# A change to a kernel

A Trainium2 kernel in Tile. Each change is traced through the code before it is run; then its result is given, and at the end why.

## The inputs

From the reference program:

~~~python
D_MODEL = 1024
BATCH = 1
SEQ = 512
DEPTH = 2
HEAD_DIM = 64
ROT_DIM = HEAD_DIM // 4
ROPE_THETA = 500000.0
DIFF_HEADS = 4
DIFF_VDIM = 2 * HEAD_DIM
DIFF_QK_WIDTH = DIFF_HEADS * 2 * HEAD_DIM
DIFF_V_WIDTH = DIFF_HEADS * DIFF_VDIM
DIL_HEADS = 8
DIL_WIDTH = DIL_HEADS * HEAD_DIM
DIL_PATTERNS = ((128, 1), (512, 4), (2048, 16))
RNN_WIDTH = D_MODEL
LRU_BLOCKS = 16
LRU_BLOCK = RNN_WIDTH // LRU_BLOCKS
LRU_C = 8.0
CONV_WIDTH = 4
N_BRANCHES = 3
Q_BLOCK = 128
MEM_TOKENS = 256
XATTN_HEADS = 4
XATTN_HEAD_DIM = D_MODEL // XATTN_HEADS
FFN_HIDDEN = -(-8 * D_MODEL // (3 * 256)) * 256
DEEPNORM_ALPHA = (2 * DEPTH) ** 0.25
DEEPNORM_BETA = (8 * DEPTH) ** -0.25
LN_EPS = 1e-5
IN_SPLITS = (DIFF_QK_WIDTH, DIFF_QK_WIDTH, DIFF_V_WIDTH, RNN_WIDTH, RNN_WIDTH,
             DIL_WIDTH, DIL_WIDTH, DIL_WIDTH, N_BRANCHES * D_MODEL)
IN_WIDTH = sum(IN_SPLITS)
kernel_name = "hybrid_diffattn_rglru_dilated_deepnorm"
_drawn_inputs = setup_inputs
def setup_inputs(seed: int = 0) -> dict:
    key = jax.random.key(seed)
    ks = iter(jax.random.split(key, 32))
    nrm = lambda shape, scale: jax.random.normal(next(ks), shape, jnp.float32) * scale
    L, D = DEPTH, D_MODEL
    u = jax.random.uniform(next(ks), (L, RNN_WIDTH), jnp.float32, minval=0.9, maxval=0.999)
    p = u ** (1.0 / LRU_C)
    lru_lambda = jnp.log(p) - jnp.log1p(-p)
    return {
        "x": nrm((BATCH, SEQ, D), 1.0),
        "mem": nrm((BATCH, MEM_TOKENS, D), 1.0),
        "w_in": nrm((L, D, IN_WIDTH), D ** -0.5),
        "lam_qk": nrm((L, 4, HEAD_DIM), 0.1),
        "diff_subln": 1.0 + nrm((L, DIFF_VDIM), 0.05),
        "conv_w": nrm((L, CONV_WIDTH, RNN_WIDTH), CONV_WIDTH ** -0.5),
        "conv_b": nrm((L, RNN_WIDTH), 0.01),
        "gate_w": nrm((L, 2, LRU_BLOCKS, LRU_BLOCK, LRU_BLOCK), LRU_BLOCK ** -0.5),
        "gate_b": nrm((L, 2, RNN_WIDTH), 0.01),
        "lru_lambda": lru_lambda,
        "w_br_a": nrm((L, DIFF_V_WIDTH, D), DIFF_V_WIDTH ** -0.5),
        "w_br_b": nrm((L, RNN_WIDTH, D), RNN_WIDTH ** -0.5),
        "w_br_c": nrm((L, DIL_WIDTH, D), DIL_WIDTH ** -0.5),
        "w_out": nrm((L, D, D), D ** -0.5 * DEEPNORM_BETA),
        "ln1_g": 1.0 + nrm((L, D), 0.02),
        "ln1_b": nrm((L, D), 0.02),
        "xq": nrm((L, D, D), D ** -0.5),
        "xkv": nrm((L, D, 2 * D), D ** -0.5),
        "xo": nrm((L, D, D), D ** -0.5 * DEEPNORM_BETA),
        "ln2_g": 1.0 + nrm((L, D), 0.02),
        "ln2_b": nrm((L, D), 0.02),
        "w_up": nrm((L, D, 2 * FFN_HIDDEN), D ** -0.5),
        "w_down": nrm((L, FFN_HIDDEN, D), FFN_HIDDEN ** -0.5 * DEEPNORM_BETA),
        "ln3_g": 1.0 + nrm((L, D), 0.02),
        "ln3_b": nrm((L, D), 0.02),
    }
def setup_inputs(seed=0):
    import zlib
    import numpy as np
    out = dict(_drawn_inputs(seed))
    spreads = {}
    factors = {'diff_subln': 5.267, 'conv_b': 6.954, 'gate_b': 64.0}
    for name, (base, spread) in spreads.items():
        noise = np.random.default_rng([zlib.crc32(name.encode()), seed]).standard_normal(out[name].shape)
        drawn = base * np.exp(spread * noise) if base else spread * noise
        out[name] = __import__('jax').numpy.asarray(drawn.astype(out[name].dtype))
    for name, factor in factors.items():
        out[name] = (out[name] * factor).astype(out[name].dtype)
    return out
~~~

## The kernel

This version passes the check below.

~~~python
import math
from contextlib import ExitStack
import numpy as np
import concourse.bass as bass
import concourse.tile as tile
from concourse import mybir
from concourse.masks import make_identity
from concourse._compat import with_exitstack
F32 = mybir.dt.float32
F32R = mybir.dt.float32r
AF = mybir.ActivationFunctionType
ALU = mybir.AluOpType
AX = mybir.AxisListType
P = 128
D = 1024
S = 512
L = 2
MEM = 256
HID = 2816
NT = S // P
KT = D // P
ALPHA = (2 * L) ** 0.25
LN_EPS = 1e-5
COEF = 0.5 / ALPHA
EPS_LN = LN_EPS / (ALPHA * ALPHA)
GROUPS = ((0, 12), (12, 10))
OFF_AQ, OFF_AK, OFF_AV, OFF_RX, OFF_RG, OFF_CQ, OFF_CK, OFF_CV, OFF_GL = (
    0, 512, 1024, 1536, 2560, 3584, 4096, 4608, 5120)
NEG = -1.0e30
NCOLS = 65
class Step:
    def __init__(self, kind, chunks, **kw):
        self.kind = kind
        self.chunks = chunks
        self.act = None
        self.post = None
        self.pre = None
        self.need = ()
        self.pairs = 3
        self.__dict__.update(kw)
def make_program():
    chunks, steps = [], []
    def ch(name, l, k0, nk, c0, nc_):
        chunks.append((name, l, k0, nk, c0, nc_))
        return len(chunks) - 1
    def tile_step(name, l, c0, act, post, n0=0, n1=S, **kw):
        c = ch(name, l, 0, KT, c0, P)
        st = Step("a", [c], act=act, post=post, nk=KT, ncol=P, off=0, n0=n0, n1=n1, **kw)
        steps.append(st)
        return st
    def group(name, l, k0, nk, c0, act, post, pairs, tokens=NT, needs=None, pre=None):
        cs = [ch(name, l, k0 + 2 * k, 2, c0, 512) for k in range(nk // 2)]
        for t in range(tokens):
            st = Step("b", cs, act=act, post=post + (t,), t=t, pairs=pairs)
            if needs:
                st.need = tuple(n.format(t=t) for n in needs)
            if pre and t == 0:
                st.pre = pre
            steps.append(st)
    for l in range(L):
        def a_heads(h0, h1):
            for h in range(h0, h1):
                tile_step("w_in", l, OFF_AQ + P * h, "x", ("rope", l, "A", h, 0), pairs=6)
                tile_step("w_in", l, OFF_AK + P * h, "x", ("rope", l, "A", h, 1), pairs=6)
        if l == 0:
            a_heads(0, 2)
            group("w_in", l, 0, KT, OFF_AV, "x", ("v", l, "A"), 6)
            a_heads(2, 4)
        else:
            group("w_in", l, 0, KT, OFF_AV, "x", ("v", l, "A"), 6,
                  needs=("x%d_3_{t}" % (l - 1),))
            a_heads(0, 4)
        def c_pair(u):
            tile_step("w_in", l, OFF_CQ + P * u, "x", ("rope", l, "C", u, 0))
            tile_step("w_in", l, OFF_CK + P * u, "x", ("rope", l, "C", u, 1))
        def gates(br, *ns):
            for n in ns:
                tile_step("w_in", l, OFF_GL + {"A": 0, "B": D, "C": 2 * D}[br] + P * n, "x",
                          ("gate", l, br, n))
        def project(br, n):
            c = ch({"A": "w_br_a", "C": "w_br_c"}[br], l, 0, 4, P * n, 2 * P)
            for m in (0, 1):
                steps.append(Step("a", [c], act="o" + br, post=("merge", l, br, n + m), nk=4,
                                  ncol=2 * P, off=P * m, n0=0, n1=S, need=("o%s%d" % (br, l),)))
        group("w_in", l, 0, KT, OFF_CV, "x", ("v", l, "C"), 6)
        gates("A", *range(KT))
        c_pair(0)
        gates("C", 0)
        c_pair(1)
        project("A", 0)
        project("A", 2)
        c_pair(2)
        project("A", 4)
        project("A", 6)
        c_pair(3)
        for n in range(KT):
            st = tile_step("w_in", l, OFF_RX + P * n, "x", ("rx", l, n))
            if n == 0:
                st.pre = ("gw", l)
            tile_step("w_in", l, OFF_RG + P * n, "x", ("rg", l, n))
            if n < KT - 1:
                gates("C", n + 1)
            if n in (3, 4, 5, 7):
                project("C", {3: 0, 4: 2, 5: 4, 7: 6}[n])
        for n in range(KT):
            tile_step("w_in", l, OFF_GL + D + P * n, "x", ("gate", l, "B", n))
        for n in range(KT):
            tile_step("w_br_b", l, P * n, "oB", ("merge", l, "B", n), need=("oB%d" % l,),
                      pre=("mem", l) if n == 5 else None)
        for kt in range(2):
            tile_step("xkv", l, P * kt, "mem", ("memk", l, kt), n0=0, n1=MEM, pairs=5)
        for h in range(2):
            group("w_out", l, 0, KT, 512 * h, "m", ("ln", l, 1, h), 5,
                  needs=("m%d" % l,))
        for kt in range(2, KT):
            tile_step("xkv", l, P * kt, "mem", ("memk", l, kt), n0=0, n1=MEM, pairs=5)
        group("xkv", l, 0, KT, D, "mem", ("memv", l, 0), 6, tokens=2)
        for kt in range(KT):
            tile_step("xq", l, P * kt, "x", ("xq", l, kt), pairs=4,
                      need=tuple("x%d_1_%d" % (l, t) for t in range(NT)))
        group("xkv", l, 0, KT, D + 512, "mem", ("memv", l, 1), 5, tokens=2)
        for h in range(2):
            group("xo", l, 0, KT, 512 * h, "ox", ("ln", l, 2, h), 6,
                  needs=("ox%d_{t}" % l,))
        for gi, (j0, nj) in enumerate(GROUPS):
            if gi == 0:
                cs = [ch("w_up", l, 0, KT, HID * (i % 2) + P * (i // 2), P) for i in range(4)]
                for hf in range(2):
                    for i in range(4):
                        steps.append(Step(
                            "a", [cs[i]], act="x", nk=KT, ncol=P, off=0,
                            n0=256 * hf, n1=256 * hf + 256, bank="up%d" % i,
                            post=("up", l, i // 2, i % 2) if hf else None, pairs=6,
                            need=("x%d_2_%d" % (l, 2 * hf), "x%d_2_%d" % (l, 2 * hf + 1))))
            for j in range(j0 + (2 if gi == 0 else 0), j0 + nj):
                tile_step("w_up", l, P * j, "x", ("up", l, j, 0), pairs=6)
                tile_step("w_up", l, HID + P * j, "x", ("up", l, j, 1), pairs=6)
            for h in range(2):
                group("w_down", l, j0, nj, 512 * h, "h",
                      ("ln", l, 3, h) if gi else ("acc", l, h), 7)
    return chunks, steps
@with_exitstack
def kernel_body(
    ctx: ExitStack,
    tc: tile.TileContext,
    x_in: bass.AP,
    xT_in: bass.AP,
    memT_in: bass.AP,
    wts: bass.AP,
    cols_in: bass.AP,
    gw_in: bass.AP,
    lam_in: bass.AP,
    lnp_in: bass.AP,
    tabs_in: bass.AP,
    out: bass.AP,
):
    nc = tc.nc
    chunks, steps = make_program()
    NCH = len(chunks)
    cp = ctx.enter_context(tc.tile_pool(name="cp", bufs=1))
    big = ctx.enter_context(tc.tile_pool(name="big", bufs=1))
    psp = ctx.enter_context(tc.tile_pool(name="psp", bufs=1, space=bass.MemoryType.PSUM))
    ctx.enter_context(tc.manual_schedule())
    count = [0]
    def nm(s):
        count[0] += 1
        return "%s_%d" % (s, count[0])
    def a4(s, shape, dt=F32):
        return big.tile([P] + shape, dt, tag="a4", name=nm(s), bufs=37)
    def t2(s, width=S):
        return big.tile([P, width], F32, tag="t2", name=nm(s), bufs=16)
    def t2r(s):
        return big.tile([P, S], F32R, tag="t2", name=nm(s), bufs=16)
    def small(s):
        return big.tile([P, 16], F32, tag="sm", name=nm(s), bufs=24)
    def bank(s="ps"):
        return psp.tile([P, 512], F32, tag="bank", name=nm(s), bufs=8)
    def f(ap):
        return ap.bitcast(F32)
    V, A, G, T = nc.vector, nc.scalar, nc.gpsimd, nc.tensor
    def const(s, shape):
        return cp.tile([P] + shape, F32, tag=s, name=s)
    x_res = [const("x%d" % t, [D]) for t in range(NT)]
    tabs = const("tabs", [4, S])
    ropeC, ropeS, maskA, maskC = (tabs[:, i, :] for i in range(4))
    ident = const("ident", [P])
    cols = const("cols", [L, NCOLS])
    hb = const("hb", [L, 16])
    sp4 = const("sp4", [L, KT])
    nsp4 = const("nsp4", [L, KT])
    gain = const("gain", [L])
    neglam = const("neglam", [L])
    expo = const("expo", [1])
    def conv_w(l, k, n):
        return cols[:, l, k * 8 + n:k * 8 + n + 1]
    def conv_b(l, n):
        return cols[:, l, 32 + n:33 + n]
    last_use = [0] * NCH
    first_use = [None] * NCH
    for s, st in enumerate(steps):
        for c in st.chunks:
            last_use[c] = s
            if first_use[c] is None:
                first_use[c] = s
    raws, hi, lo = {}, {}, {}
    ptr = {"raw": 0, "split": 0}
    RAW_AHEAD = 3
    def load_raw():
        c = ptr["raw"]
        if c >= NCH:
            return
        raws[c] = a4("raw", [1024])
        nc.sync.dma_start(raws[c], wts[c])
        ptr["raw"] += 1
    def split_chunk(s):
        c = ptr["split"]
        while ptr["raw"] <= c:
            load_raw()
        h, lw, raw = a4("whi", [1024], F32R), a4("wlo", [1024], F32R), raws.pop(c)
        A.copy(h, raw)
        V.tensor_tensor(lw, raw, f(h), ALU.subtract)
        hi[c], lo[c] = h, lw
        ptr["split"] += 1
    def refill(s, pairs, limit):
        n = 0
        while ptr["split"] < NCH and n < limit:
            done = sum(1 for c in hi if last_use[c] <= s)
            if len(hi) - done >= pairs:
                break
            split_chunk(min(s, len(steps) - 1))
            n += 1
        for c in [c for c in hi if last_use[c] <= s]:
            del hi[c], lo[c]
        while ptr["raw"] < min(NCH, ptr["split"] + RAW_AHEAD):
            load_raw()
    acts = {}
    done = {}
    active, queue, fresh, arriving = [], [], [], []
    def mark(k):
        done[k] = done.get(k, 0) + 1
    goals = {}
    for l in range(L):
        goals["oA%d" % l] = goals["oC%d" % l] = 16
        goals["oB%d" % l] = KT
        goals["m%d" % l] = KT
        for t in range(NT):
            goals["ox%d_%d" % (l, t)] = 4
    def met(k):
        return done.get(k, 0) >= goals.get(k, 1)
    def step_side(g):
        try:
            next(g)
            return True
        except StopIteration:
            return False
    def advance():
        for g in list(active):
            if not step_side(g):
                active.remove(g)
        for _ in range(2 if queue and queue[0][0] == "x" else 1):
            if queue:
                g = queue.pop(0)[1]
                if step_side(g):
                    active.append(g)
        active.extend(fresh)
        fresh.clear()
        queue.extend(arriving)
        arriving.clear()
    def new_act(name, n):
        acts[name] = [(a4(name + "h", [2, S], F32R), a4(name + "l", [2, S], F32R))
                      for _ in range((n + 1) // 2)]
        return acts[name]
    def act_of(name, kt):
        h, lw = acts[name][kt // 2]
        return h[:, kt % 2, :], lw[:, kt % 2, :]
    def scores(sc, qk, c, i, w):
        qh, ql, kk = qk
        r = slice(64 * c, 64 * c + 64)
        T.matmul(sc[:, :w], qh[:, c, i * P:(i + 1) * P], kk[:, c, :w], start=True, stop=False)
        T.matmul(sc[:, :w], ql[r, i * P:(i + 1) * P], kk[r, c, :w], start=False, stop=True)
    def attn_a(l, h, i, qk):
        w = (i + 1) * P
        st = small("st")
        pr = [t2("pr"), t2("pr")]
        for c in range(2):
            sc = bank("sc")
            scores(sc, qk, c, i, w)
            V.tensor_tensor_reduce(pr[c][:, :w], sc[:, :w], maskA[:, (3 - i) * P:], -0.125, -NEG,
                                   ALU.add, ALU.min, st[:, c:c + 1])
        for c in range(2):
            A.activation(pr[c][:, :w], pr[c][:, :w], AF.Exp, scale=-1.0, bias=st[:, c:c + 1],
                         accum_out=st[:, 2 + c:3 + c])
        yield
        V.reciprocal(st[:, 4:6], st[:, 2:4])
        V.tensor_scalar(st[:, 6:7], st[:, 5:6], neglam[:, l:l + 1], None, ALU.mult)
        V.tensor_scalar(pr[0][:, :w], pr[0][:, :w], st[:, 4:5], None, ALU.mult)
        V.scalar_tensor_tensor(pr[0][:, :w], pr[1][:, :w], st[:, 6:7], pr[0][:, :w],
                               ALU.mult, ALU.add)
        yield
        tp = bank("tp")
        for j in range(i + 1):
            T.transpose(tp[:, j * P:(j + 1) * P], pr[0][:, j * P:(j + 1) * P], ident)
        wT = t2("wT")
        A.copy(wT[:, :w], tp[:, :w])
        yield
        o = bank("o")
        for j in range(i + 1):
            T.matmul(o[:, :P], wT[:, j * P:(j + 1) * P], acts["vA"][j][:, h * P:(h + 1) * P],
                     start=(j == 0), stop=(j == i))
        on = t2("on")
        A.activation(on[:, P:2 * P], o[:, :P], AF.Square, scale=1.0 / math.sqrt(P),
                     accum_out=st[:, 7:8])
        V.tensor_scalar(st[:, 8:9], st[:, 7:8], LN_EPS, None, ALU.add)
        G.tensor_tensor(st[:, 9:10], st[:, 8:9], expo, ALU.pow)
        V.tensor_scalar(on[:, :P], o[:, :P], st[:, 9:10], None, ALU.mult)
        yield
        ot = bank("ot")
        T.transpose(ot[:, :P], on[:, :P], ident)
        dh, dl = (a[:, i * P:(i + 1) * P] for a in act_of("oA", h))
        A.activation(dh, ot[:, :P], AF.Copy, scale=gain[:, l:l + 1])
        V.scalar_tensor_tensor(dl, ot[:, :P], gain[:, l:l + 1], f(dh), ALU.mult, ALU.subtract)
        mark("oA%d" % l)
    def attn_c(l, u, i, qk):
        w = (i + 1) * P
        st = small("st")
        pr = [t2("pr"), t2("pr")]
        for c in range(2):
            sc = bank("sc")
            scores(sc, qk, c, i, w)
            V.tensor_tensor_reduce(pr[c][:, :w], sc[:, :w], maskC[:, (3 - i) * P:], -0.125, -NEG,
                                   ALU.add, ALU.min, st[:, c:c + 1])
        for c in range(2):
            A.activation(pr[c][:, :w], pr[c][:, :w], AF.Exp, scale=-1.0, bias=st[:, c:c + 1],
                         accum_out=st[:, 2 + c:3 + c])
        yield
        V.reciprocal(st[:, 4:6], st[:, 2:4])
        for c in range(2):
            V.tensor_scalar(pr[c][:, :w], pr[c][:, :w], st[:, 4 + c:5 + c], None, ALU.mult)
        yield
        wT = [t2("wT"), t2("wT")]
        for c in range(2):
            tp = bank("tp")
            for j in range(i + 1):
                T.transpose(tp[:, j * P:(j + 1) * P], pr[c][:, j * P:(j + 1) * P], ident)
            A.copy(wT[c][:, :w], tp[:, :w])
        yield
        o = bank("o")
        for c in range(2):
            for j in range(i + 1):
                T.matmul(o[64 * c:64 * c + 64, :P],
                         acts["vC"][j][:, (2 * u + c) * 64:(2 * u + c + 1) * 64],
                         wT[c][:, j * P:(j + 1) * P], start=(j == 0), stop=(j == i))
        dh, dl = (a[:, i * P:(i + 1) * P] for a in act_of("oC", u))
        A.copy(dh, o[:, :P])
        V.tensor_tensor(dl, o[:, :P], f(dh), ALU.subtract)
        mark("oC%d" % l)
    def attn_x(l, h, i, q):
        st = small("st")
        sc = bank("sc")
        for k in range(2):
            T.matmul(sc[:, :MEM], q[:, k, i * P:(i + 1) * P],
                     acts["mk"][h // 2][:, 2 * (h % 2) + k, :], start=(k == 0), stop=(k == 1))
        pr = t2("pr")
        V.tensor_reduce(st[:, 0:1], sc[:, :MEM], axis=AX.X, op=ALU.max)
        V.tensor_scalar(st[:, 1:2], st[:, 0:1], -0.0625, None, ALU.mult)
        A.activation(pr[:, :MEM], sc[:, :MEM], AF.Exp, scale=0.0625, bias=st[:, 1:2],
                     accum_out=st[:, 2:3])
        V.reciprocal(st[:, 3:4], st[:, 2:3])
        V.tensor_scalar(pr[:, :MEM], pr[:, :MEM], st[:, 3:4], None, ALU.mult)
        yield
        tp = bank("tp")
        for j in range(2):
            T.transpose(tp[:, j * P:(j + 1) * P], pr[:, j * P:(j + 1) * P], ident)
        wT = t2("wT")
        A.copy(wT[:, :MEM], tp[:, :MEM])
        yield
        o = bank("o")
        for k in range(2):
            for j in range(2):
                T.matmul(o[:, k * P:(k + 1) * P],
                         acts["mv"][j][:, h * 256 + k * P:h * 256 + (k + 1) * P],
                         wT[:, j * P:(j + 1) * P], start=(j == 0), stop=(j == 1))
        oh, ol = acts["ox"][h]
        ov = o[:, :2 * P].rearrange("p (a b) -> p a b", a=2)
        A.copy(oh[:, :, i * P:(i + 1) * P], ov)
        V.tensor_tensor(ol[:, :, i * P:(i + 1) * P], ov, f(oh[:, :, i * P:(i + 1) * P]),
                        ALU.subtract)
        mark("ox%d_%d" % (l, i))
    lnst, lnp = {}, {}
    def ln_item(l, which, t, waits):
        st, xt = lnst.pop(t), x_res[t]
        gb, bb = lnp["g"], lnp["b"]
        V.bn_aggr(st[:, 12:14], st[:, 0:12])
        V.tensor_scalar(st[:, 14:15], st[:, 13:14], EPS_LN, None, ALU.add)
        G.tensor_tensor(st[:, 15:16], st[:, 14:15], expo, ALU.pow)
        V.scalar_tensor_tensor(xt, xt, st[:, 12:13], gb, ALU.subtract, ALU.mult)
        V.scalar_tensor_tensor(xt, xt, st[:, 15:16], bb, ALU.mult, ALU.add)
        if l == L - 1 and which == 3:
            nc.sync.dma_start(out[t * P:(t + 1) * P, :], xt)
            return
        for _ in range(waits):
            yield
        if t == 0:
            new_act("x", KT)
        for q in range(2):
            tp = bank("tp")
            for k in range(4):
                T.transpose(tp[:, k * P:(k + 1) * P],
                            xt[:, (4 * q + k) * P:(4 * q + k + 1) * P], ident)
            for k in range(2):
                xh, xl = acts["x"][2 * q + k]
                src = tp[:, 2 * k * P:2 * (k + 1) * P].rearrange("p (a b) -> p a b", a=2)
                dh, dl = xh[:, :, t * P:(t + 1) * P], xl[:, :, t * P:(t + 1) * P]
                A.copy(dh, src)
                V.tensor_tensor(dl, src, f(dh), ALU.subtract)
        mark("x%d_%d_%d" % (l, which, t))
    bt = {}
    def b_item(l, n):
        xc = bt.pop(("xc", n))
        yield
        yield
        gwt = acts["gw"][n // 4]
        zr, zi = bank("zr"), bank("zi")
        T.matmul(zr, gwt[:, n % 4, 0, :], xc, start=True, stop=True)
        T.matmul(zi, gwt[:, n % 4, 1, :], xc, start=True, stop=True)
        tr, ti = t2("tr"), t2("ti")
        A.activation(tr, zr, AF.Tanh, scale=0.5, bias=hb[:, l, n:n + 1])
        A.activation(ti, zi, AF.Tanh, scale=0.5, bias=hb[:, l, 8 + n:9 + n])
        yield
        if n % 2 == 0:
            bt["m"] = a4("m", [2, S])
        mp = bt["m"]
        a, m = t2("a"), mp[:, n % 2, :]
        A.activation(a, tr, AF.Exp, scale=nsp4[:, l, n:n + 1], bias=nsp4[:, l, n:n + 1])
        A.activation(tr, tr, AF.Tanh, scale=sp4[:, l, n:n + 1], bias=sp4[:, l, n:n + 1])
        A.activation(m, a, AF.Square)
        V.scalar_tensor_tensor(ti, ti, 1.0, xc, ALU.add, ALU.mult)
        yield
        V.scalar_tensor_tensor(m, m, 1.0, tr, ALU.add, ALU.mult)
        bt[("s", n)] = (a, ti, m)
        if n % 2 == 0:
            return
        yield
        A.activation(mp, mp, AF.Sqrt, scale=0.25)
        yield
        for k in (n - 1, n):
            a, ti, m = bt[("s", k)]
            G.tensor_tensor(ti, ti, m, ALU.mult)
        yield
        for k in (n - 1, n):
            a, ti, m = bt.pop(("s", k))
            V.tensor_tensor_scan(m, a, ti, 0.0, ALU.mult, ALU.add)
            V.scalar_tensor_tensor(m, bt.pop(("ge", k)), 0.5, m, ALU.mult, ALU.mult)
            dh, dl = act_of("oB", k)
            A.copy(dh, m)
            V.tensor_tensor(dl, m, f(dh), ALU.subtract)
            mark("oB%d" % l)
    store = {}
    def rope_item(ps, l, br, h, which):
        raw, sh = t2("raw"), t2("sh")
        A.copy(raw, ps)
        V.stream_shuffle(sh, ps, [(j + 8) % 16 if j < 16 else j for j in range(32)])
        G.tensor_tensor(raw, raw, ropeC, ALU.mult)
        G.tensor_tensor(sh, sh, ropeS, ALU.mult)
        yield
        st = a4("qk" + br, [2, S], F32R)
        a, b = slice(0, 64), slice(64, P)
        V.tensor_tensor(raw, raw, sh, ALU.add)
        A.copy(st[a, 0, :], raw[a])
        A.copy(st[b, 1, :], raw[b])
        yield
        if which == 0:
            ql = t2r("ql")
            V.tensor_tensor(ql[a], raw[a], f(st[a, 0, :]), ALU.subtract)
            V.tensor_tensor(ql[b], raw[b], f(st[b, 1, :]), ALU.subtract)
            nc.sync.dma_start(f(st[b, 0, :]), f(st[a, 0, :]))
            nc.sync.dma_start(f(st[a, 1, :]), f(st[b, 1, :]))
            store[br, h] = (st, ql)
            return
        V.tensor_tensor(st[b, 0, :], raw[a], f(st[a, 0, :]), ALU.subtract)
        V.tensor_tensor(st[a, 1, :], raw[b], f(st[b, 1, :]), ALU.subtract)
        qk = store.pop((br, h)) + (st,)
        if h == 0:
            new_act("o" + br, 4)
        make = attn_a if br == "A" else attn_c
        launch = [(br, make(l, h, i, qk)) for i in range(NT)]
        if done.get("v%s%d" % (br, l), 0) < NT:
            store.setdefault("wait" + br, []).extend(launch)
        else:
            arriving.extend(launch)
    def post_rope(ps, l, br, h, which):
        g = rope_item(ps, l, br, h, which)
        next(g)
        fresh.append(g)
    def post_v(ps, l, br, t):
        if t == 0:
            acts["v" + br] = []
        if t % 2 == 0:
            store["v"] = a4("v" + br, [2, S])
        d = store["v"][:, t % 2, :]
        acts["v" + br].append(d)
        A.copy(d, ps)
        mark("v%s%d" % (br, l))
        if t == NT - 1:
            arriving.extend(store.pop("wait" + br, []))
    def post_gate(ps, l, br, n):
        if n % 2 == 0:
            store["g", br, n // 2] = a4("g", [2, S])
        A.activation(store["g", br, n // 2][:, n % 2, :], ps, AF.Tanh, scale=0.5)
    def post_merge(ps, l, br, n):
        g = store["g", br, n // 2][:, n % 2, :]
        if br == "A":
            if n % 2 == 0:
                store[("acc", n // 2)] = a4("acc", [2, S])
            V.scalar_tensor_tensor(store[("acc", n // 2)][:, n % 2, :], g, 1.0, ps,
                                   ALU.add, ALU.mult)
            return
        acc = store[("acc", n // 2)][:, n % 2, :]
        V.scalar_tensor_tensor(g, g, 1.0, ps, ALU.add, ALU.mult)
        V.tensor_tensor(acc, acc, g, ALU.add)
        if br == "B":
            if n == 0:
                acts["m"] = []
            if n % 2 == 0:
                acts["m"].append((a4("mh", [2, S], F32R), a4("ml", [2, S], F32R)))
            dh, dl = act_of("m", n)
            A.copy(dh, acc)
            V.tensor_tensor(dl, acc, f(dh), ALU.subtract)
            mark("m%d" % l)
    def post_rx(ps, l, n):
        if n == 0:
            acts["oB"] = []
        if n % 2 == 0:
            acts["oB"].append((a4("bh", [2, S], F32R), a4("bl", [2, S], F32R)))
        xc = t2("xc")
        V.tensor_scalar(xc, ps, conv_w(l, 3, n), conv_b(l, n), ALU.mult, ALU.add)
        for k in range(2, -1, -1):
            V.scalar_tensor_tensor(xc[:, 3 - k:], ps[:, :S - 3 + k], conv_w(l, k, n), xc[:, 3 - k:],
                                   ALU.mult, ALU.add)
        bt[("xc", n)] = xc
        g = b_item(l, n)
        next(g)
        fresh.append(g)
    def post_rg(ps, l, n):
        q, ge = t2("gq"), t2("ge")
        A.activation(q, ps, AF.Square)
        V.tensor_scalar(q, q, 0.044715, 1.0, ALU.mult, ALU.add)
        V.tensor_tensor(q, q, ps, ALU.mult)
        A.activation(q, q, AF.Tanh, scale=math.sqrt(2.0 / math.pi))
        V.scalar_tensor_tensor(ge, q, 1.0, ps, ALU.add, ALU.mult)
        bt[("ge", n)] = ge
    def post_ln(ps, l, which, half, t):
        if half == 0:
            lnst[t] = small("ln")
            if t == 0:
                load_lnp(l, which)
        xs = x_res[t][:, half * 512:(half + 1) * 512]
        co = {1: COEF, 2: 1.0 / ALPHA, 3: COEF}[which]
        V.scalar_tensor_tensor(xs, ps, co, xs, ALU.mult, ALU.add)
        V.bn_stats(lnst[t][:, 6 * half:6 * half + 6], xs)
        if half == 1:
            waits = 3 if which == 1 or (which == 2 and t == NT - 1) else 1
            g = ln_item(l, which, t, waits)
            if step_side(g):
                fresh.append(g)
    def load_lnp(l, which):
        for i, k in enumerate("gb"):
            tl = a4("ln" + k, [1024])
            nc.sync.dma_start(tl, lnp_in[l, which - 1, i].partition_broadcast(P))
            lnp[k] = tl
    def post_acc(ps, l, half, t):
        xs = x_res[t][:, half * 512:(half + 1) * 512]
        V.scalar_tensor_tensor(xs, ps, COEF, xs, ALU.mult, ALU.add)
    def post_memk(ps, l, kt):
        if kt == 0:
            acts["mk"] = [a4("mk", [4, MEM]), a4("mk", [4, MEM])]
        A.copy(acts["mk"][kt // 4][:, kt % 4, :], ps[:, :MEM])
    def post_memv(ps, l, half, t):
        if half == 0 and t == 0:
            acts["mv"] = [a4("mv", [1024]), a4("mv", [1024])]
        A.copy(acts["mv"][t][:, 512 * half:512 * half + 512], ps)
        if half == 1 and t == 1:
            mark("vx%d" % l)
            arriving.extend(store.pop("waitX", []))
    def post_xq(ps, l, kt):
        h = kt // 2
        if kt == 0:
            new_act("ox", KT)
        if kt % 2 == 0:
            store["xq"] = a4("xq", [2, S])
        A.copy(store["xq"][:, kt % 2, :], ps)
        if kt % 2 == 1:
            items = [("x", attn_x(l, h, i, store["xq"])) for i in range(NT)]
            if h < 2 or "vx%d" % l in done:
                arriving.extend(items)
            else:
                store.setdefault("waitX", []).extend(items)
    def post_up(ps, l, j, which):
        if which == 0:
            g = t2("fg")
            A.activation(g, ps, AF.Tanh, scale=0.5)
            V.scalar_tensor_tensor(g, g, 1.0, ps, ALU.add, ALU.mult)
            store["fg", j] = g
            return
        g = store.pop(("fg", j))
        if j in (GROUPS[0][0], GROUPS[1][0]):
            acts["h"] = []
            store["j0"] = j
        if (j - store["j0"]) % 2 == 0:
            acts["h"].append((a4("hh", [2, S], F32R), a4("hl", [2, S], F32R)))
        dh, dl = act_of("h", j - store["j0"])
        V.tensor_tensor(g, g, ps, ALU.mult)
        A.copy(dh, g)
        V.tensor_tensor(dl, g, f(dh), ALU.subtract)
    POST = {"rope": post_rope, "v": post_v, "gate": post_gate, "merge": post_merge, "rx": post_rx,
            "rg": post_rg, "ln": post_ln, "acc": post_acc, "memk": post_memk, "memv": post_memv,
            "xq": post_xq, "up": post_up}
    def split_act(pairs, raws_):
        for (h, lw), r in zip(pairs, raws_):
            A.copy(h, r)
            V.tensor_tensor(lw, r, f(h), ALU.subtract)
    def pre_mem(l):
        rs = []
        acts["mem"] = []
        for q in range(2):
            r = a4("mraw", [4, MEM])
            nc.sync.dma_start(r, memT_in[:, 4 * q:4 * q + 4, :])
            h, lw = a4("mh", [4, MEM], F32R), a4("ml", [4, MEM], F32R)
            A.copy(h, r)
            V.tensor_tensor(lw, r, f(h), ALU.subtract)
            acts["mem"].append((h, lw))
    def pre_gw(l):
        acts["gw"] = []
        for q in range(2):
            g = a4("gw", [4, 2, P])
            nc.sync.dma_start(g, gw_in[l, :, 4 * q:4 * q + 4])
            acts["gw"].append(g)
    PRE = {"mem": pre_mem, "gw": pre_gw}
    banks = {}
    def emit_main(st):
        if st.kind == "a":
            key = getattr(st, "bank", None)
            if key is None:
                ps = bank("ps")
            else:
                if key not in banks:
                    banks[key] = bank("ps")
                ps = banks[key]
                if st.post:
                    del banks[key]
            c = st.chunks[0]
            for kt in range(st.nk):
                if st.act == "mem":
                    mh, ml = acts["mem"][kt // 4]
                    xh, xl = mh[:, kt % 4, :], ml[:, kt % 4, :]
                else:
                    xh, xl = act_of(st.act, kt)
                o = kt * st.ncol + st.off
                wh, wl = hi[c][:, o:o + P], lo[c][:, o:o + P]
                xh, xl = xh[:, st.n0:st.n1], xl[:, st.n0:st.n1]
                pv = ps[:, st.n0:st.n1]
                T.matmul(pv, wh, xh, start=(kt == 0), stop=False)
                T.matmul(pv, wh, xl, start=False, stop=False)
                T.matmul(pv, wl, xh, start=False, stop=(kt == st.nk - 1))
            return ps
        ps = bank("ps")
        n = 2 * len(st.chunks)
        for i in range(n):
            c = st.chunks[i // 2]
            if st.act == "mem":
                mh, ml = acts["mem"][i // 4]
                xh, xl = mh[:, i % 4, :], ml[:, i % 4, :]
            else:
                xh, xl = act_of(st.act, i)
            xh, xl = xh[:, st.t * P:(st.t + 1) * P], xl[:, st.t * P:(st.t + 1) * P]
            o = 512 * (i % 2)
            wh, wl = hi[c][:, o:o + 512], lo[c][:, o:o + 512]
            T.matmul(ps, xh, wh, start=(i == 0), stop=False)
            T.matmul(ps, xh, wl, start=False, stop=False)
            T.matmul(ps, xl, wh, start=False, stop=(i == n - 1))
        return ps
    load_raw()
    xr = []
    for q in range(4):
        r = a4("xr", [2, S])
        nc.sync.dma_start(r, xT_in[:, 2 * q:2 * q + 2, :])
        xr.append(r)
    load_raw()
    nc.sync.dma_start(tabs, tabs_in)
    new_act("x", KT)
    h0, l0, r0 = a4("whi", [1024], F32R), a4("wlo", [1024], F32R), raws.pop(0)
    A.copy(h0, r0)
    V.tensor_tensor(l0, r0, f(h0), ALU.subtract)
    hi[0], lo[0] = h0, l0
    ptr["split"] = 1
    split_act(acts["x"], xr)
    make_identity(nc, ident)
    V.memset(expo, -0.5)
    def setup_params():
        nc.sync.dma_start(cols, cols_in.rearrange("l p c -> p l c"))
        lq = t2("lq")
        nc.sync.dma_start(lq, lam_in.partition_broadcast(P))
        for t in range(NT):
            nc.sync.dma_start(x_res[t], x_in[t * P:(t + 1) * P, :])
        for l in range(L):
            A.activation(hb[:, l, :], cols[:, l, 40:56], AF.Copy, scale=0.5)
            li = 0.8 - 0.6 * math.exp(-0.3 * l)
            V.tensor_scalar(gain[:, l:l + 1], cols[:, l, 64:65], 1.0 - li, None, ALU.mult)
        s1 = small("s1")
        pr = t2("lp")
        for l in range(L):
            o = l * 256
            V.tensor_tensor(pr[:, o:o + 64], lq[:, o:o + 64], lq[:, o + 64:o + 128], ALU.mult)
            V.tensor_tensor(pr[:, o + 64:o + 128], lq[:, o + 128:o + 192], lq[:, o + 192:o + 256],
                            ALU.mult)
            V.tensor_reduce(s1[:, 2 * l:2 * l + 2],
                            pr[:, o:o + 128].rearrange("p (a b) -> p a b", a=2),
                            axis=AX.X, op=ALU.add)
        A.activation(s1[:, 4:8], s1[:, 0:4], AF.Exp)
        for l in range(L):
            li = 0.8 - 0.6 * math.exp(-0.3 * l)
            V.scalar_tensor_tensor(neglam[:, l:l + 1], s1[:, 5 + 2 * l:6 + 2 * l], -li,
                                   s1[:, 4 + 2 * l:5 + 2 * l], ALU.add, ALU.subtract)
    def setup_decay():
        s1, e, z, acc = small("s1"), small("e"), small("z"), small("acc")
        lam = cols[:, :, 56:64]
        zz, ee, aa = (t.rearrange("p (l n) -> p l n", l=2) for t in (z, e, acc))
        V.tensor_scalar(zz, lam, -1.0, None, ALU.mult)
        V.tensor_tensor(aa, zz, lam, ALU.max)
        A.activation(e, acc, AF.Exp, scale=-1.0)
        V.tensor_scalar(acc, e, 2.0, None, ALU.add)
        V.reciprocal(acc, acc)
        V.tensor_tensor(e, e, acc, ALU.mult)
        V.tensor_tensor(s1, e, e, ALU.mult)
        V.tensor_scalar(acc, s1, 1.0 / 21.0, None, ALU.mult)
        for k in range(9, 0, -1):
            V.scalar_tensor_tensor(acc, acc, 1.0 / (2 * k + 1), s1, ALU.add, ALU.mult)
        V.scalar_tensor_tensor(acc, acc, 1.0, e, ALU.add, ALU.mult)
        V.tensor_scalar(z, z, 0.0, 4.0, ALU.max, ALU.mult)
        fl = sp4.rearrange("p l n -> p (l n)")
        V.scalar_tensor_tensor(fl, acc, 8.0, z, ALU.mult, ALU.add)
        V.tensor_scalar(nsp4.rearrange("p l n -> p (l n)"), fl, -1.0, None, ALU.mult)
    prev = None
    refill(-1, 2, 1)
    for s, st in enumerate(steps):
        if s:
            refill(s - 1, steps[s - 1].pairs, 2)
        while ptr["split"] <= max(st.chunks):
            split_chunk(s)
        if prev is not None and prev[0].post:
            POST[prev[0].post[0]](prev[1], *prev[0].post[1:])
        if s == 1:
            setup_params()
        if s == 20:
            setup_decay()
        if st.pre:
            PRE[st.pre[0]](*st.pre[1:])
        advance()
        while not all(met(k) for k in st.need):
            print('forced', s, st.post, st.need)
            assert active or queue or fresh or arriving, (s, st.need)
            advance()
        prev = (st, emit_main(st))
    POST[prev[0].post[0]](prev[1], *prev[0].post[1:])
    while active or queue or fresh or arriving:
        advance()
_INS = ["x_in", "xT_in", "memT_in", "wts", "cols_in", "gw_in", "lam_in", "lnp_in", "tabs_in"]
def _tables():
    pos = np.arange(S, dtype=np.float32)
    half = 8
    inv = np.power(np.float32(500000.0), (-2.0 * np.arange(half, dtype=np.float32) / 16).astype(np.float32))
    ang = (pos[None, :] * inv[:, None].astype(np.float32)).astype(np.float32)
    cos, sin = np.cos(ang), np.sin(ang)
    tabs = np.zeros((P, 4, S), np.float32)
    tabs[:, 0, :] = 1.0
    for b in (0, 64):
        tabs[b:b + 8, 0], tabs[b + 8:b + 16, 0] = cos, cos
        tabs[b:b + 8, 1], tabs[b + 8:b + 16, 1] = -sin, sin
    d = 384 + np.arange(P)[:, None] - np.arange(S)[None, :]
    tabs[:, 2] = np.where(d >= 0, 0.0, NEG)
    c = ((d >= 0) & (d <= 128)).astype(int) + ((d >= 0) & (d % 4 == 0)) + ((d >= 0) & (d % 16 == 0))
    tabs[:, 3] = np.where(c > 0, 8.0 * np.log(np.maximum(c, 1)), NEG)
    return tabs
def _layout(inp):
    inp = {k: np.asarray(v) for k, v in inp.items()}
    chunks, _ = make_program()
    wts = np.empty((len(chunks), P, 1024), np.float32)
    for i, (name, l, k0, nk, c0, ncol) in enumerate(chunks):
        w = inp[name][l][k0 * P:(k0 + nk) * P, c0:c0 + ncol]
        wts[i] = w.reshape(nk, P, ncol).transpose(1, 0, 2).reshape(P, 1024)
    x = inp["x"].reshape(S, D)
    xT = x.T.reshape(KT, P, S).transpose(1, 0, 2)
    memT = inp["mem"].reshape(MEM, D).T.reshape(KT, P, MEM).transpose(1, 0, 2)
    cols = np.zeros((L, P, NCOLS), np.float32)
    gw = np.zeros((L, P, KT, 2, P), np.float32)
    lnp = np.empty((L, 3, 2, D), np.float32)
    for l in range(L):
        for k in range(4):
            cols[l, :, k * 8:(k + 1) * 8] = inp["conv_w"][l, k].reshape(8, P).T
        cols[l, :, 32:40] = inp["conv_b"][l].reshape(8, P).T
        for g in range(2):
            cols[l, :, 40 + 8 * g:48 + 8 * g] = inp["gate_b"][l, g].reshape(8, P).T
            for n in range(16):
                o = 64 * (n % 2)
                gw[l, o:o + 64, n // 2, g, o:o + 64] = inp["gate_w"][l, g, n]
        cols[l, :, 56:64] = inp["lru_lambda"][l].reshape(8, P).T
        cols[l, :, 64] = inp["diff_subln"][l]
        for i in range(3):
            lnp[l, i, 0] = inp["ln%d_g" % (i + 1)][l]
            lnp[l, i, 1] = inp["ln%d_b" % (i + 1)][l]
    return {"x_in": x, "xT_in": xT, "memT_in": memT, "wts": wts, "cols_in": cols, "gw_in": gw,
            "lam_in": inp["lam_qk"].reshape(-1), "lnp_in": lnp, "tabs_in": _tables()}
def kernel(**inputs):
    import concourse.bacc as _bacc
    from concourse.bass_utils import run_bass_kernel_spmd as _run
    laid = _layout(inputs)
    nc = _bacc.Bacc("TRN2", target_bir_lowering=False, num_devices=1)
    arrays, args = {}, []
    for name in _INS:
        a = np.ascontiguousarray(laid[name])
        arrays[f"in_{name}_dram"] = a
        args.append(nc.dram_tensor(f"in_{name}_dram", a.shape, F32, kind="ExternalInput").ap())
    args.append(nc.dram_tensor("out_0_dram", (S, D), F32, kind="ExternalOutput").ap())
    with tile.TileContext(nc) as tc:
        kernel_body(tc, *args)
    r = _run(nc, [arrays], core_ids=[0])
    return np.asarray(r.results[0]["out_0_dram"]).reshape(1, S, D)
~~~

## The check

Each version is built for the chip and then run in the instruction-level simulator with its race detector on. The run must end, and the outputs must be finite and agree with the reference within bounds. A version can fail by a data race, a semaphore race, a deadlock, NaN or inf, wrong values, a read of memory that it has not written, or a refusal by the build. The simulator fills memory that was never written with NaN and refuses most reads of bytes that still belong to an earlier tile. Tile gives a tile its slot at its first write; tiles of one tag take their slots in the order in which the code first writes them, while other ready work may be reordered; a deadlock over slots is found when the kernel is built.

## Change 1, to the kernel above

~~~diff
--- before.py
+++ after.py
@@ -202,7 +202,7 @@
             last_use[c] = s
             if first_use[c] is None:
                 first_use[c] = s
-    raws, hi, lo = {}, {}, {}
+    raws, hi, lo, late = {}, {}, {}, []
     ptr = {"raw": 0, "split": 0}
     RAW_AHEAD = 3
     def load_raw():
@@ -218,9 +218,13 @@
             load_raw()
         h, lw, raw = a4("whi", [1024], F32R), a4("wlo", [1024], F32R), raws.pop(c)
         A.copy(h, raw)
-        V.tensor_tensor(lw, raw, f(h), ALU.subtract)
         hi[c], lo[c] = h, lw
+        late.append((lw, raw, h, G if chunks[c][0] == "xkv" and chunks[c][4] < D else V))
         ptr["split"] += 1
+    def flush():
+        for lw, raw, h, eng in late:
+            eng.tensor_tensor(lw, raw, f(h), ALU.subtract)
+        late.clear()
     def refill(s, pairs, limit):
         n = 0
         while ptr["split"] < NCH and n < limit:
@@ -257,7 +261,7 @@
         for g in list(active):
             if not step_side(g):
                 active.remove(g)
-        for _ in range(2 if queue and queue[0][0] == "x" else 1):
+        for _ in range({"x": 2, "y": 4}.get(queue[0][0], 1) if queue else 0):
             if queue:
                 g = queue.pop(0)[1]
                 if step_side(g):
@@ -312,6 +316,7 @@
                      accum_out=st[:, 7:8])
         V.tensor_scalar(st[:, 8:9], st[:, 7:8], LN_EPS, None, ALU.add)
         G.tensor_tensor(st[:, 9:10], st[:, 8:9], expo, ALU.pow)
+        yield
         V.tensor_scalar(on[:, :P], o[:, :P], st[:, 9:10], None, ALU.mult)
         yield
         ot = bank("ot")
@@ -590,7 +595,7 @@
             store["xq"] = a4("xq", [2, S])
         A.copy(store["xq"][:, kt % 2, :], ps)
         if kt % 2 == 1:
-            items = [("x", attn_x(l, h, i, store["xq"])) for i in range(NT)]
+            items = [("x" if h < 3 else "y", attn_x(l, h, i, store["xq"])) for i in range(NT)]
             if h < 2 or "vx%d" % l in done:
                 arriving.extend(items)
             else:
@@ -742,11 +747,13 @@
         V.tensor_scalar(nsp4.rearrange("p l n -> p (l n)"), fl, -1.0, None, ALU.mult)
     prev = None
     refill(-1, 2, 1)
+    flush()
     for s, st in enumerate(steps):
         if s:
             refill(s - 1, steps[s - 1].pairs, 2)
         while ptr["split"] <= max(st.chunks):
             split_chunk(s)
+            flush()
         if prev is not None and prev[0].post:
             POST[prev[0].post[0]](prev[1], *prev[0].post[1:])
         if s == 1:
@@ -761,6 +768,7 @@
             assert active or queue or fresh or arriving, (s, st.need)
             advance()
         prev = (st, emit_main(st))
+        flush()
     POST[prev[0].post[0]](prev[1], *prev[0].post[1:])
     while active or queue or fresh or arriving:
         advance()
~~~

### Trace

1. The diff, hunk by hunk.
   - `raws, hi, lo, late`: adds a Python list of pending subtractions.
   - `split_chunk`: the write of `lw` (name "wlo", an a4 slot) leaves the function. A tuple `(lw, raw, h, engine)` is queued, with engine `G` for `xkv` chunks with `c0 < D` and `V` otherwise.
   - `flush()`: emits every queued subtraction and empties the list.
   - `advance`: an item tagged "y" at the queue head starts four items, "x" two, anything else one.
   - `attn_a`: one extra `yield` between the `G` pow and the scaling of `on`, so bank `o` and `on` live one advance longer.
   - `post_xq`: head 3 items are tagged "y".
   - Main loop: `flush()` after the first `refill`, inside the `while ptr["split"] <= max(st.chunks)` loop, and after each `emit_main(st)`.

2. Who writes `lo[c]` before its first read? `split_chunk` stores the tile name with `hi[c], lo[c] = h, lw`, but nothing writes `lw` until a flush. `emit_main` reads `lo[c]` through `wl`. A chunk split by `refill(s - 1, ...)` is flushed only inside the `while` loop (if that loop runs) or after `emit_main(st)`. Question: does any step need a chunk that the refill just before it split, with the `while` loop idle?

3. Start of the run. Chunk 0 is split and written directly. `refill(-1, 2, 1)` adds chunk 1, then `flush()`. At s=0, chunk 0 is used. At s=1, pairs 6 and limit 2: chunks 2, 3 are split, chunk 1 is used, flush. At s=2: 4, 5 are added, 2 used. At s=3: live {3,4,5}, 6 and 7 added, 3 used, flush. At s=4 (group V, chunks 4..7): live {4,5,6,7}, 8 and 9 added; 4..7 were all flushed by the end of s=3. This closes for the first group.

4. Second group, `OFF_CV`, chunks 12..15, steps 12..15. At s=8 the live set is {8,9} and 10, 11 are added; s=9 adds 12, 13; s=10 adds 14, 15; s=11 adds 16; s=12 adds 17. All of 12..15 were flushed before s=12. This closes too.

5. The long stretch of "a" steps with `pairs = 3`. At s=16 the live set is {16,17} plus 18, 19. Afterwards each refill tops up to three live chunks only when fewer than three remain. The step uses the oldest live chunk, which was flushed earlier. A `project` chunk is shared by two steps and stays live until its second, so the count of three holds. No fault here up to the last `w_br_b` step.

6. Next transition: `w_br_b` n=7 (pairs 3), `memk` kt=0 (pairs 5), `memk` kt=1 (pairs 5), then `group("w_out", ..., needs=("m%d" % l,))` for h=0. Name the chunks mk0, mk1, wo0, wo1, wo2, wo3, wo4. Chunk numbers follow this step order, because `ch` is called as the steps are made.
   - Before mk0: the refill uses 3 pairs, so the live set is {mk0, mk1, wo0}.
   - Before mk1: `steps[s - 1].pairs` is 5. `hi` is {mk0, mk1, wo0}, done = 1, live = 2. Two are split, wo1 and wo2 (limit 2). After mk1's `emit_main`, both are flushed.
   - Before `w_out` t=0: pairs is still 5 (from mk1). `hi` is {mk1, wo0, wo1, wo2}, done = 1. 3 < 5 splits wo3; 4 < 5 splits wo4; n = 2 stops. `late` holds wo3 and wo4.

7. Does the `while` loop rescue it? `max(st.chunks)` is wo3, and `ptr["split"]` is now the number after wo4. The condition `ptr["split"] <= max(st.chunks)` is false, so its inner `flush()` is not reached. `POST`, `advance` and the `met` loop contain no flush. `PRE` does not run for this step, and neither `pre_mem` nor `pre_gw` flushes.

8. `emit_main` for `w_out` t=0 is a "b" step with 4 chunks, n = 8. For i = 6 and 7 it takes `c = st.chunks[3]`, which is wo3, and issues `T.matmul(ps, xh, wl, start=False, stop=False)` with `wl = lo[wo3][:, o:o + 512]`. The only writer, `eng.tensor_tensor(lw, raw, f(h), ALU.subtract)`, is emitted by the `flush()` after this call. The tile has had no write and so no slot when it is read. No scheduler can turn a later write in program order into the producer of an earlier read; the dependency drawn would be the reverse one.

9. Is this one site? The transition from `xq` kt=7 (pairs 4) to the `memv` half 1 group is similar: before that group the live set is three, and the refill adds the fourth chunk of the group, again without the `while` loop. Between the two `xo` groups with pairs 6, two chunks remain and two are added, exactly the four needed, so two are read unwritten. The fault recurs. Between the two `w_out` groups (pairs 5), only three are live after refill, so the `while` loop runs and flushes: harmless there.

10. The engine choice. `G` subtracts `raw` and `h`, both in SBUF, into `lw` in SBUF. The Trainium skill's PSUM page forbids only PSUM operands for GpSimd, and none appears. Operands are [P, 1024] on equal partitions. Closed.

11. The extra `yield` in `attn_a`. Per advance with one launch, the banks first written after `o` and before the scaling read are a younger item's `tp`, the two `sc` of the new item, the main `ps`, and the next advance's `ot`: five, against 8 slots. `on` holds one further t2 slot out of 16 for one advance. `acts["vA"]` is unaffected. No cycle shows.

12. The "y" launches. Four `attn_x` items each write one `sc` bank, and its readers are emitted before the first `yield`, so no bank is held across items. `queue[0][0]` is guarded by `if queue`. The older `if queue:` inside the loop covers exhaustion. Closed.

13. Weighing. The read of `lo[wo3]` before its only write is fixed by the Python trace at layer 0, independent of timing, and is the earliest such site found. The bank and slot questions close. The expected failure is a read of a tile never written. The build might object to the slotless tile in its own way, which the printed lines do not settle, but the fault itself is a read of unwritten memory.

Verdict before the run: it reads memory that it has not written, or goes out of bounds (chance of passing: 3 in 100).

### Result

The version read memory that it had not written, or went out of bounds.

~~~text
RuntimeError: Attempt to read data for sbuf tensor wlo_867_4474 (id: 619) accessed memory that's potentially conflicting with
  - bh_734_3609 (line 169, id: 514)
~~~

## Trying a fix

Steps 6 to 8 found this: `wlo_867_4474` (id 619) is a low half read before its deferred write, likely wo3; its address overlaps `bh_734_3609` (line 169, id 514), an earlier tile. Step 9's sites share the slip. The repair must flush pending needed chunks before `emit_main`.

~~~diff
--- before.py
+++ after.py
@@ -768,4 +768,6 @@
             assert active or queue or fresh or arriving, (s, st.need)
             advance()
+        if max(st.chunks) >= ptr["split"] - len(late):
+            flush()
         prev = (st, emit_main(st))
         flush()
~~~

Chunks are split in number order, so `late` always holds the last `len(late)` of them, and the test catches every step that needs one. Their subtractions then precede the matmuls, while other steps keep the deferral. The risk is slots: a flush before the matmuls cannot use a4 slots they release, and a deferred `raw` is held beside its new `lw`. A group's first step releases none of its own pairs, so a deadlock looks unlikely. Chance of passing: 87 in 100.

The patched version passed the check.

The passing run confirms that the low halves are written before the matmuls that read them and that no slot deadlock or further fault shows in the check; it was not run on a chip. The patch cures the fault. It also emits pending halves that the step does not need, but `emit_main` holds only TensorE work, so the VectorE and GpSimd orders stay as the change set them. No part of the change is given up.

## Why change 1 failed

The rule comes from the code: a `wlo` tile must be written by an emitted instruction before a matmul reads it. Before the change, `V.tensor_tensor(lw, raw, f(h), ALU.subtract)` inside `split_chunk` ensured that. A chip would be harmed too (not run): Tile draws the dependency the other way, so the later write waits for the earlier matmul and not the matmul for the write, and it would multiply by stale data.

The trace in hindsight. Steps 6 to 8 decided it, and the recount agrees. The further sites in step 9 recount correctly as well: one pending chunk at the second `memv` group, two at the second `xo` group. The trace omitted the first `w_down` group of each layer, where five chunks are live and the sixth is pending, and the `OFF_AV` group that opens layer 1, where two chunks are live and the other two are pending. The condition in the patched version covers all of them. The failing run settles step 13's doubt: the build did not object, and the simulator refused the read. The patched version keeps the extra `yield` and the "y" launches, which supports steps 11 and 12 in the simulator only.

To carry over. When a producer is moved from the place that registers a tile to a deferred flush, compare the first pending index with the highest index the next consumer reads, especially where single-chunk steps give way to a multi-chunk group and at group-to-group transitions.
